# A change to a kernel

A Trainium2 kernel in Tile. Each change is traced through the code before it is run; then its result is given, and at the end why.

## The inputs

From the reference program:

~~~python
D_MODEL = 1024
BATCH = 1
SEQ = 1024
DEPTH = 1
N_MEM = 256
SB_HEADS = 8
SB_HEAD_DIM = 64
SB_WIDTH = SB_HEADS * SB_HEAD_DIM
ML_HEADS = 4
ML_HEAD_DIM = 128
ML_WIDTH = ML_HEADS * ML_HEAD_DIM
ML_CONV = 4
ML_CHUNK = 128
XA_HEADS = 4
XA_HEAD_DIM = 128
XA_WIDTH = XA_HEADS * XA_HEAD_DIM
N_BRANCH = 3
D_FF = 2816
FF_CONV = 3
Q_BLOCK = 128
EPS = 1e-6
IN_SIZES = (SB_WIDTH, SB_WIDTH, SB_WIDTH, ML_WIDTH, ML_WIDTH, ML_WIDTH, ML_WIDTH,
            ML_HEADS, ML_HEADS, XA_WIDTH, N_BRANCH * D_MODEL)
IN_TOTAL = sum(IN_SIZES)
kernel_name = 'stickbreak_mlstm_memxattn_convffn_hybrid'
_drawn_inputs = setup_inputs
def setup_inputs(seed: int = 0) -> dict:
    key = jax.random.key(seed)
    ks = jax.random.split(key, 24)
    def nrm(k, shape, scale):
        return jax.random.normal(k, shape, jnp.float32) * scale
    def gain(k, shape):
        return 1.0 + 0.02 * jax.random.normal(k, shape, jnp.float32)
    return {
        'x': nrm(ks[0], (BATCH, SEQ, D_MODEL), 1.0),
        'mem': nrm(ks[1], (BATCH, N_MEM, D_MODEL), 1.0),
        'g_mix': gain(ks[2], (DEPTH, D_MODEL)),
        'w_in': nrm(ks[3], (DEPTH, D_MODEL, IN_TOTAL), D_MODEL ** -0.5),
        'ml_conv_w': nrm(ks[4], (DEPTH, ML_CONV, 2 * ML_WIDTH), ML_CONV ** -0.5),
        'ml_conv_b': nrm(ks[5], (DEPTH, 2 * ML_WIDTH), 0.01),
        'ml_b_i': nrm(ks[6], (DEPTH, ML_HEADS), 0.1),
        'ml_b_f': jnp.linspace(3.0, 6.0, ML_HEADS, dtype=jnp.float32)[None, :] + nrm(ks[7], (DEPTH, ML_HEADS), 0.1),
        'ml_g_out': gain(ks[8], (DEPTH, ML_HEADS, ML_HEAD_DIM)),
        'g_mem': gain(ks[9], (DEPTH, D_MODEL)),
        'w_mem_kv': nrm(ks[10], (DEPTH, D_MODEL, 2 * XA_WIDTH), D_MODEL ** -0.5),
        'xa_g_q': gain(ks[11], (DEPTH, XA_HEAD_DIM)),
        'xa_g_k': gain(ks[12], (DEPTH, XA_HEAD_DIM)),
        'w_sb_out': nrm(ks[13], (DEPTH, SB_WIDTH, D_MODEL), SB_WIDTH ** -0.5),
        'w_ml_out': nrm(ks[14], (DEPTH, ML_WIDTH, D_MODEL), ML_WIDTH ** -0.5),
        'w_xa_out': nrm(ks[15], (DEPTH, XA_WIDTH, D_MODEL), XA_WIDTH ** -0.5),
        'w_o': nrm(ks[16], (DEPTH, D_MODEL, D_MODEL), D_MODEL ** -0.5),
        'g_ffn': gain(ks[17], (DEPTH, D_MODEL)),
        'w_up': nrm(ks[18], (DEPTH, D_MODEL, 2 * D_FF), D_MODEL ** -0.5),
        'ff_conv_w': nrm(ks[19], (DEPTH, FF_CONV, 2 * D_FF), FF_CONV ** -0.5),
        'ff_conv_b': nrm(ks[20], (DEPTH, 2 * D_FF), 0.01),
        'w_down': nrm(ks[21], (DEPTH, D_FF, D_MODEL), D_FF ** -0.5),
    }
def setup_inputs(seed=0):
    import zlib
    import numpy as np
    out = dict(_drawn_inputs(seed))
    spreads = {}
    factors = {'g_mix': 4.01,
     'ml_conv_b': 64.0,
     'ml_b_i': 200.0,
     'ml_g_out': 96.2,
     'g_mem': 8.0,
     'xa_g_q': 8.0,
     'xa_g_k': 8.0,
     'g_ffn': 13.711,
     'ff_conv_b': 27.327}
    for name, (base, spread) in spreads.items():
        noise = np.random.default_rng([zlib.crc32(name.encode()), seed]).standard_normal(out[name].shape)
        drawn = base * np.exp(spread * noise) if base else spread * noise
        out[name] = __import__('jax').numpy.asarray(drawn.astype(out[name].dtype))
    for name, factor in factors.items():
        out[name] = (out[name] * factor).astype(out[name].dtype)
    return out
~~~

## The kernel

This version passes the check below. Parts that the changes do not touch are left out, as marked.

~~~python
import itertools
import math
from contextlib import ExitStack
import concourse.bass as bass
import concourse.tile as tile
from concourse import mybir
from concourse.masks import make_identity
from concourse._compat import with_exitstack
F32 = mybir.dt.float32
F32R = mybir.dt.float32r
AF = mybir.ActivationFunctionType
ALU = mybir.AluOpType
AX = mybir.AxisListType
PSUM = bass.MemoryType.PSUM
DRAM = bass.MemoryType.DRAM
P = 128
D = 1024
S = 1024
HALF = 512
KT = D // P
NMEM = 256
SBH, SBD = 8, 64
MLH, MLD = 4, 128
XAH, XAD = 4, 128
DFF = 2816
NF = DFF // P
NCH = S // P
EPS = 1e-6
NEG = -1.0
C_GMIX, C_GMEM, C_GFFN, C_CW, C_CB, C_GOUT, C_GQ, C_GK, C_FW, C_FB, C_BI, C_BF, C_END = (
    0, 8, 16, 24, 56, 64, 68, 69, 70, 202, 246, 247, 248)
T_SBQ, T_SBK, T_MLQ, T_MLK, T_MLO, T_XAQ, T_GATE = 0, 4, 8, 12, 16, 20, 24
@with_exitstack
def tile_hybrid_layer(ctx: ExitStack, tc: tile.TileContext, xT, memT, vecs, w_t, w_n, w_kv, w_if,
                      w_br, w_o, w_up, w_dn, outT):
    nc = tc.nc
    const = ctx.enter_context(tc.tile_pool(name="const", bufs=1))
    sb = ctx.enter_context(tc.tile_pool(name="sb", bufs=1))
    mx = ExitStack()
    mlp = mx.enter_context(tc.tile_pool(name="mlp", bufs=1))
    ps = ctx.enter_context(tc.tile_pool(name="ps", bufs=2, space=PSUM))
    px1 = ExitStack()
    psx = [px1.enter_context(tc.tile_pool(name="psx1", bufs=1, space=PSUM))]
    dr = ctx.enter_context(tc.tile_pool(name="dr", bufs=1, space=DRAM))
    uid = [0]
    def nm(s):
        uid[0] += 1
        return f"{s}_{uid[0]}"
    BUFS = {"h": 16, "pg": 16, "U": 5, "y": 2, "sx": 1, "raw": 2, "whi": 2, "wlo": 2, "hf": 4, "me": 2,
            "mw": 4, "sm": 22, "px": 2}
    late = [None]
    def T(shape, tag, dt=F32, bufs=None):
        pool = {"mw": mlp, "mst": mlp, "px": late[0], "sx": late[0]}.get(tag, sb)
        return pool.tile(shape, dt, tag=tag, name=nm(tag), bufs=bufs or BUFS[tag])
    def page(tag="pg", dt=F32):
        return T([P, S], tag, dt)
    def half(dt=F32):
        return T([P, HALF], "hf", dt)
    def wide():
        return T([P, S], "U")
    def two(tag):
        return psx[0].tile([P, 2, HALF], F32, tag=tag, name=nm("ps_" + tag), bufs=1)
    spare = {}
    def small(n, p=P):
        return T([p, n], "sm")
    def bank(tag):
        if tag in ("pj", "pv"):
            return ps.tile([P, HALF], F32, tag=tag, name=nm("ps_" + tag), bufs=2)
        if px1 is not None:
            if not spare.get(tag):
                t = two(tag)
                spare[tag] = [t[:, 1], t[:, 0]]
            return spare[tag].pop()
        return psx[0].tile([P, HALF], F32, tag=tag, name=nm("ps_" + tag), bufs=2)
    def dtile(shape, name):
        return dr.tile(shape, F32, tag=name, name=name)
    def hs(h):
        return slice(h * HALF, (h + 1) * HALF)
    def ts(t):
        return slice(t * P, (t + 1) * P)
    raw_id = T([P, P], "hf")
    make_identity(nc, raw_id)
    ident_r = const.tile([P, P], F32R, tag="ident", name="ident")
    nc.vector.tensor_copy(ident_r, raw_id)
    ident = ident_r.bitcast(F32)
    ones = const.tile([P, P], F32, tag="ones", name="ones")
    nc.vector.memset(ones, 1.0)
    ones_r = const.tile([P, 2], F32R, tag="ones_r", name="ones_r")
    nc.vector.tensor_copy(ones_r, ones[:, :2])
    nhalf = const.tile([P, 8], F32, tag="nhalf", name="nhalf")
    nc.vector.memset(nhalf, -0.5)
    vec = const.tile([P, C_END], F32, tag="vec", name="vec")
    def col(i, n=1):
        return vec[:, i:i + n]
    SOON = 40
    def split(src, hi, lo, eng=None):
        nc.scalar.activation(hi, src, AF.Copy)
        (eng or nc.vector).tensor_sub(lo, src, hi.bitcast(F32))
    def wsplit(src, tag=None, eng=None, raw=None):
        if raw is None:
            raw = T([P, S], "raw")
            nc.sync.dma_start(raw, src)
        hi = T([P, S], tag or "whi", F32R)
        lo = T([P, S], tag or "wlo", F32R)
        split(raw, hi, lo, eng)
        return hi, lo
    def mm3(out, lh, ll, rh, rl, start, stop, more=False):
        nc.tensor.matmul(out, lh, rh, start=start, stop=False, skip_group_check=more)
        nc.tensor.matmul(out, lh, rl, start=False, stop=False, skip_group_check=more)
        nc.tensor.matmul(out, ll, rh, start=False, stop=stop, skip_group_check=more)
    def rstd_cols(ps_cols, n, width):
        c = small(8)[:, :n]
        nc.vector.tensor_scalar(c, ps_cols, 1.0 / width, EPS, op0=ALU.mult, op1=ALU.add)
        r = small(8)[:, :n]
        nc.gpsimd.tensor_tensor(r, c, nhalf[:, :n], op=ALU.pow)
        return r
    def rstd(acc, n):
        nt = n // P
        pc = bank("tr")
        for t in range(nt):
            nc.tensor.matmul(pc[:, t:t + 1], acc[:, ts(t)], ones[:, :1], start=True, stop=True)
        return rstd_cols(pc[:, :nt], nt, D)
    def rstd_rows(acc, n):
        return spread(rstd(acc, n), n // P)
    def spread(r, nt):
        n = nt * P
        dg = half()
        for t in range(nt):
            nc.vector.tensor_scalar(dg[:, ts(t)], ident, r[:, t:t + 1], None, op0=ALU.mult)
        pb = bank("tr")
        nc.tensor.matmul(pb[:, :n], ones, dg[:, :n], start=True, stop=True)
        return pb[:, :n]
# ... lines 133 to 137 left out
    def mem_load(j):
        t = T([P, S], "y")
        mraw.append(t)
        nc.sync.dma_start(t.rearrange("p (k m) -> p k m", k=4), memT[4 * j:4 * j + 4].rearrange("k p m -> p k m"))
        for i in range(4):
            c = slice(i * NMEM, (i + 1) * NMEM)
            nc.scalar.activation(mg[j][:, c], t[:, c], AF.Copy, scale=col(C_GMEM + 4 * j + i))
    mtags = itertools.cycle(("raw", "whi", "wlo"))
    def mem_w(which, b):
        t = T([P, S], next(mtags))
        nc.sync.dma_start(t, w_kv[which, b])
        return t
    gqk = const.tile([P, 1], F32, tag="gqk", name="gqk")
    nc.vector.tensor_mul(gqk, col(C_GQ), col(C_GK))
    xkv_d = dtile([XAH, P, 2, NMEM], "xkv_d")
    def mem_stats():
        for t in mraw:
            nc.scalar.activation(t, t, AF.Square)
        a = mraw[0]
        nc.vector.tensor_add(a, a, mraw[1])
        for n in (512, 256):
            nc.vector.tensor_add(a[:, :n], a[:, :n], a[:, n:2 * n])
        pc = bank("tr")
        for t in range(2):
            nc.tensor.matmul(pc[:, t:t + 1], a[:, ts(t)], ones[:, :1], start=True, stop=True)
        return rstd_cols(pc[:, :2], 2, D)
    def mem_mm(pm, w, b):
        for m in range(2):
            for kk in range(2):
                k = 2 * b + kk
                c = slice((k % 4) * NMEM + m * P, (k % 4) * NMEM + (m + 1) * P)
                nc.tensor.matmul(pm[m], mg[k // 4][:, c], w[:, hs(kk)], start=(k == 0), stop=(k == KT - 1))
# ... lines 170 to 183 left out
    def mem_keys_out(kns):
        for m, kn in enumerate(kns):
            pt = bank("tr")
            for h in range(XAH):
                nc.tensor.transpose(pt[:, ts(h)], kn[:, ts(h)], ident)
            kt = half()
            nc.vector.tensor_scalar(kt, pt, gqk, None, op0=ALU.mult)
            nc.sync.dma_start(xkv_d[:, :, 0, ts(m)].rearrange("h p m -> p h m"), kt.rearrange("p (h m) -> p h m", h=XAH))
    def mem_values(pm, rm):
        for m in range(2):
            v = half()
            nc.scalar.activation(v, pm[m], AF.Copy, scale=rm[:, m:m + 1])
            nc.sync.dma_start(xkv_d[:, :, 1, ts(m)].rearrange("h p v -> p h v"), v.rearrange("p (h v) -> p h v", h=XAH))
# ... lines 197 to 199 left out
    def x_page(h, i):
        t = page()
        nc.sync.dma_start(t.rearrange("p (k r) -> p k r", k=2),
                          xT[2 * i:2 * i + 2, :, hs(h)].rearrange("k p r -> p k r"))
        return t
    def x_stats(xp):
        acc = []
        for i in range(4):
            sq = wide()
            nc.scalar.activation(sq, xp[i], AF.Square)
            acc.append(sq)
            if i:
                nc.vector.tensor_add(acc[0], acc[0], sq)
        a = acc[0][:, hs(0)]
        nc.vector.tensor_add(a, a, acc[0][:, hs(1)])
        return a
    def x_norm(h, xp, rows):
        for j in range(4):
            t = wide()
            for k in (2 * j, 2 * j + 1):
                u = t[:, hs(k % 2)]
                nc.vector.scalar_tensor_tensor(u, xp[j][:, hs(k % 2)], col(C_GMIX + k), rows, op0=ALU.mult, op1=ALU.mult)
                split(u, hh[k][:, hs(h)], hl[k][:, hs(h)])
            nc.sync.dma_start(hn_d[h, j], t)
# ... lines 224 to 238 left out
        src = wraw[:, :, 4 * g:4 * g + 4]
# ... lines 240 to 252 left out
    for b in range(1, 4):
        mem_mm(pv, wv[b], b)
    def proj(src, rh, rl, consume, halves=(1, 0), tag="pj"):
        wh, wl = wsplit(src)
        for h in halves:
            p = bank(tag() if callable(tag) else tag)
            for k in range(KT):
                mm3(p, wh[:, ts(k)], wl[:, ts(k)], rh[k][:, hs(h)], rl[k][:, hs(h)], k == 0, k == KT - 1)
            consume(h, p)
    def proj_in(i, consume):
        proj(w_t[i], hh, hl, consume)
    def proj_chunks(src, consume, halves=(1, 0)):
        with tc.high_priority(offset=SOON):
            wh, wl = wsplit(src)
        for h in halves:
            p = bank("pj")
            for k in range(KT):
                mm3(p, wh[:, ts(k)], wl[:, ts(k)], hh[k][:, hs(h)], hl[k][:, hs(h)], k == 0, k == KT - 1)
                if k in (1, 3, 5):
                    yield
            consume(h, p)
            yield
    def nat_chunks(which, consume, order=range(NCH - 1, -1, -1), ws=(), pauses=(3,)):
        with tc.high_priority(offset=SOON):
            ws = list(ws) + [wsplit(w_n[which, b], None if b < 2 or ws else "pg") for b in range(len(ws), 4)]
        for t in order:
            p = bank("pj")
            for k in range(KT):
                wh, wl = ws[k // 2]
                mm3(p, hh[k][:, ts(t)], hl[k][:, ts(t)], wh[:, hs(k % 2)], wl[:, hs(k % 2)],
                    k == 0, k == KT - 1)
                if k in pauses:
                    yield
            consume(t, p)
            yield
    def sb_qk(p):
        qs = [page(dt=F32R) for _ in range(2)]
        ks = [page(dt=F32R) for _ in range(2)]
        kz = [page(dt=F32R) for _ in range(2)]
        A, B = slice(0, 64), slice(64, 128)
        nc.gpsimd.memset(kz[0][B].bitcast(F32), 0.0)
        nc.gpsimd.memset(kz[1][A].bitcast(F32), 0.0)
        def eq(h, b):
            c = hs(h)
            nc.scalar.activation(qs[0][A, c], b[A], AF.Copy)
            nc.scalar.activation(qs[1][B, c], b[B], AF.Copy)
            nc.vector.tensor_sub(qs[0][B, c], b[A], qs[0][A, c].bitcast(F32))
            nc.vector.tensor_sub(qs[1][A, c], b[B], qs[1][B, c].bitcast(F32))
        def ek(h, b):
            c = hs(h)
            nc.scalar.activation(ks[0][A, c], b[A], AF.Copy)
            nc.scalar.activation(ks[1][B, c], b[B], AF.Copy)
            nc.scalar.activation(ks[0][B, c], b[A], AF.Copy)
            nc.scalar.activation(ks[1][A, c], b[B], AF.Copy)
            nc.vector.tensor_sub(kz[0][A, c], b[A], ks[0][A, c].bitcast(F32))
            nc.vector.tensor_sub(kz[1][B, c], b[B], ks[1][B, c].bitcast(F32))
        return (qs, ks, kz), lambda *a: itertools.chain(proj_chunks(w_t[T_SBQ + p], eq, *a),
                                                        proj_chunks(w_t[T_SBK + p], ek, *a))
    y_d = [dtile([4, P, S], f"y{b}_d") for b in range(3)]
    def store_y(b, j, h, src_ps):
        t = T([P, HALF], "me")
        nc.scalar.activation(t, src_ps, AF.Copy)
        nc.sync.dma_start(y_d[b][j, :, hs(h)], t)
    PIECES = [(rb, o) for rb in range(NCH - 1, -1, -1) for o in range(0, NCH - rb, 4)]
    carry = [None]
    acc_pv = [None]
    def sb_weights(p, st, rb, o):
# ... lines 320 to 323 left out
        for a in range(2):
            nc.tensor.matmul(z[:, a, :w], qs[a][:, ts(rb)], ks[a][:, c], start=True, stop=False)
            nc.tensor.matmul(z[:, a, :w], qs[a][:, ts(rb)], kz[a][:, c], start=False, stop=True)
        f, g = T([P, 2, HALF + 1], "U"), T([P, 2, HALF], "U")
        nc.scalar.activation(f[:, :, 1:w + 1], z[:, :, :w], AF.Sigmoid, scale=-0.125)
        nc.scalar.activation(g[:, :, :w], z[:, :, :w], AF.Sigmoid, scale=0.125)
        if o == 0:
            nc.gpsimd.memset(f[:, :, 0:1], 1.0)
            for t, fill in ((f[:, :, 1:P + 1], 1.0), (g[:, :, :P], 0.0)):
                nc.gpsimd.affine_select(out=t, in_=t, pattern=[[0, 2], [1, P]], compare_op=ALU.is_gt, fill=fill,
                                        base=0, channel_multiplier=-1)
        else:
            nc.vector.tensor_copy(f[:, :, 0:1], carry[0])
        for a in range(2):
            nc.vector.tensor_tensor_scan(f[:, a, 1:w + 1], f[:, a, 1:w + 1], f[:, a, 1:w + 1],
                                         1.0 if o == 0 else f[:, a, 0:1], op0=ALU.mult, op1=ALU.bypass)
        nc.vector.tensor_mul(g[:, :, :w], g[:, :, :w], f[:, :, 0:w])
        carry[0] = f[:, :, w:w + 1]
        return g
    def sb_turn(rb, o, g):
        m = min(4, NCH - rb - o)
        w = m * P
        pt = two("tr")
        for a in range(2):
            for j in range(m):
                nc.tensor.transpose(pt[:, a, ts(j)], g[:, a, ts(j)], ident)
        wt = T([P, 2, HALF], "y")
        nc.scalar.activation(wt[:, :, :w], pt[:, :, :w], AF.Copy)
        return wt
    def sb_apply(p, rb, o, wt):
        nb = NCH - rb
        m = min(4, nb - o)
        if rb % 4 == 3 and o == 0:
            acc_pv[0] = bank("pv")
        pv = acc_pv[0]
        for j in range(m):
            s = rb + o + j
            for a in range(2):
                nc.tensor.matmul(
                    pv[64 * a:64 * a + 64, ts(rb % 4)],
                    sbv[s // 2][:, s % 2, (2 * p + a) * 64:(2 * p + a + 1) * 64],
                    wt[:, a, ts(j)], start=(o + j == 0), stop=(o + j == nb - 1))
        if rb % 4 == 0 and o + 4 >= nb:
            store_y(0, p, rb // 4, pv)
    if_d = dtile([2, MLH, S], "if_d")
    def gates_if():
        for h in (1, 0):
            p = bank("pj")
            for k in range(KT):
                nc.tensor.matmul(p[:100], wif[:, k, :100], hh[k][:, hs(h)], start=(k == 0), stop=False)
                nc.tensor.matmul(p[:100], wif[:, k, :100], hl[k][:, hs(h)], start=False, stop=(k == KT - 1))
            for g in range(2):
                a, b = half(), half()
                nc.scalar.activation(a[:MLH], p[64 + 32 * g:68 + 32 * g], AF.Copy)
                nc.vector.scalar_tensor_tensor(b[:MLH], p[32 * g:32 * g + 4], vec[:MLH, C_BI + g:C_BI + g + 1],
                                               a[:MLH], op0=ALU.add, op1=ALU.add)
                nc.sync.dma_start(if_d[g, :, hs(h)], b[:MLH])
            yield
    st, chunks = sb_qk(0)
    early = []
    for b in range(2):
        raw = T([P, S], "y")
        nc.sync.dma_start(raw, w_n[0, b])
        early.append(wsplit(None, "pg", raw=raw))
    xp[0] = [x_page(0, i) for i in range(4)]
    for _ in chunks((1,)):
        pass
    sbv = {}
    def ev_sbv(t, p):
        if t % 2:
            sbv[t // 2] = T([P, 2, HALF], "pg")
        nc.scalar.activation(sbv[t // 2][:, t % 2, :], p, AF.Copy)
    gif = gates_if()
    next(gif)
    vals = nat_chunks(0, ev_sbv, ws=early)
    for _ in range(2):
        next(vals)
    a = x_stats(xp[0])
    for _ in range(1):
        next(vals)
    r = rstd(a, HALF)
    for _ in range(2):
        next(vals)
    x_norm(0, xp[0], spread(r, 4))
    for _ in range(3):
        next(vals)
    kn = mem_keys(pk, rm)
    mem_values(pv, rm)
    for _ in range(4):
        next(vals)
    mem_keys_out(kn)
    for _ in vals:
        pass
    for _ in itertools.chain(gif, chunks((0,))):
        pass
    R = NCH * MLH
    def suffix(cur, op, ring):
        s = 1
        while s < P:
            nxt = next(ring)
            nc.vector.tensor_tensor(nxt[:, :P - s], cur[:, :P - s], cur[:, s:], op=op)
            nc.vector.tensor_copy(nxt[:, P - s:], cur[:, P - s:])
            cur = nxt
            s *= 2
        return cur
    me_d = dtile([2, R, P], "me_d")
    cols = const.tile([P, 3, R], F32, tag="cols", name="cols")
    def gate_rows():
        boxes = [T([P, MLH, P], "mw") for _ in range(2)]
        gi, gf, e, u, lu, bcur, r6, r7 = (boxes[i // 4][:R, i % 4] for i in range(8))
        for g, t in ((0, gi), (1, gf)):
            nc.sync.dma_start(t, if_d[g].rearrange("h (c t) -> c h t", t=P))
        nc.scalar.activation(e, gf, AF.Abs)
        nc.scalar.activation(e, e, AF.Exp, scale=-1.0)
        nc.vector.tensor_scalar(u, e, 1.0, None, op0=ALU.add)
        nc.scalar.activation(lu, u, AF.Ln)
        nc.vector.scalar_tensor_tensor(e, u, 1.0, e, op0=ALU.subtract, op1=ALU.subtract)
        nc.vector.reciprocal(u, u)
        nc.vector.tensor_mul(e, e, u)
        nc.vector.tensor_sub(lu, lu, e)
        nc.vector.scalar_tensor_tensor(bcur, gf, 0.0, lu, op0=ALU.min, op1=ALU.subtract)
        bcum = suffix(bcur, ALU.add, itertools.cycle((r6, r7)))
        ga = gi
        nc.vector.tensor_sub(ga, gi, bcum)
        amax = suffix(ga, ALU.max, itertools.cycle((e, u)))
        bl_d = dtile([2, R], "bl_d")
        nc.sync.dma_start(bl_d[0].rearrange("(r o) -> r o", o=1), bcum[:, 0:1])
        nc.sync.dma_start(bl_d[1].rearrange("(r o) -> r o", o=1), amax[:, 0:1])
        yield
        last = wide()[:MLH, :16]
        for g in range(2):
            nc.sync.dma_start(last[:, 8 * g:8 * g + 8].rearrange("h (c o) -> h c o", o=1),
                              bl_d[g].rearrange("(c h o) -> h c o", h=MLH, o=1))
        mp = small(8, MLH)
        nc.gpsimd.memset(mp, 0.0)
        for c in range(NCH - 1, 0, -1):
            nc.gpsimd.tensor_scalar(mp[:, c - 1:c], mp[:, c:c + 1], last[:, 8 + c:9 + c], last[:, c:c + 1],
                                    op0=ALU.max, op1=ALU.add)
        mp_d = dtile([NCH, MLH], "mp_d")
        nc.sync.dma_start(mp_d.rearrange("c (h o) -> h c o", o=1), mp.rearrange("h (c o) -> h c o", o=1))
        yield
        mprev = small(1, R)
        nc.sync.dma_start(mprev, mp_d.rearrange("c (h o) -> (c h) o", o=1))
        gm, ge, gw, gfl = gf, lu, bcur, u
        nc.gpsimd.tensor_scalar(gm, amax, mprev, -1.0, op0=ALU.max, op1=ALU.mult)
        nc.scalar.activation(ge, gm, AF.Exp, bias=mprev)
        nc.scalar.activation(gw, ga, AF.Exp, bias=gm[:, 0:1])
        nc.gpsimd.tensor_sub(gfl, gm, bcum)
        nc.scalar.activation(gfl, gfl, AF.Exp)
        nc.sync.dma_start(me_d[0], gm)
        nc.sync.dma_start(me_d[1], ge)
        yield
        pt = bank("tr")
        for i, t in enumerate((ga, gw, gfl)):
            nc.tensor.transpose(pt[:, i * R:(i + 1) * R], t, ident[:R, :R])
        nc.scalar.activation(cols.rearrange("p a r -> p (a r)"), pt[:, :3 * R], AF.Copy)
        yield
    rows_step = gate_rows()
    v_d = dtile([NCH, P, HALF], "v_d")
    def ev_v(t, p):
        v = half()
        nc.scalar.activation(v, p, AF.Copy)
        nc.sync.dma_start(v_d[t], v)
    weights, turned = [], []
    def turn_next():
        p, rb, o, g = weights.pop(0)
        turned.append((p, rb, o, sb_turn(rb, o, g)))
    def apply_two():
        for _ in range(2):
            sb_apply(*turned.pop(0))
    for p in range(4):
        now = st
        if p < 3:
            st, chunks = sb_qk(p + 1)
            chunks = chunks()
        else:
            chunks = nat_chunks(1, ev_v, [0, 1, 2, 3, 7, 6, 5, 4], pauses=(1, 3, 5))
        for n, (rb, o) in enumerate(PIECES):
            g = sb_weights(p, now, rb, o)
            if len(turned) == 2:
                apply_two()
            if len(weights) == 2:
                turn_next()
            weights.append((p, rb, o, g))
            for _ in range(1 if n % 2 == 0 or n in (1, 3) else 2):
                next(chunks, None)
            if (p, n) == (0, 2):
                next(rows_step)
        if p < 3:
            for _ in chunks:
                pass
    apply_two()
    turn_next()
    next(chunks)
    next(chunks)
    turn_next()
    next(chunks)
    next(chunks)
    apply_two()
    spare.clear()
    px1.close()
    px1 = None
    psx[0] = ctx.enter_context(tc.tile_pool(name="psx2", bufs=2, space=PSUM))
    gate_d = dtile([3 * KT, P, S], "gate_d")
    def gate_out(i, h, src, dst):
        nc.scalar.activation(dst, src, AF.Tanh, scale=0.5)
        nc.sync.dma_start(gate_d[i, :, hs(h)], dst)
    cyc = [0, 0, 0, 0]
    LONG, SHORT = ["pj", "tr"], ["pv", "z"]
    RAWS = [itertools.chain(("raw", "raw", "pg"), itertools.repeat("raw")), itertools.repeat("pg")]
    def turn(i, tags):
        cyc[i] += 1
        return tags[cyc[i] % len(tags)]
    def pair(tag):
        t = T([P, 2, HALF], tag, F32R)
        return t[:, 0], t[:, 1]
    def quarter(tag):
        return [pair(tag) for _ in range(4)]
    def qring(src, soon=SOON):
        t = pair(turn(0, ("whi", "wlo")))
        with tc.high_priority(offset=soon):
            split(src, *t)
        return t
    def prod(p, a, b, start=True):
        for k in range(4):
            mm3(p, a[0][:, ts(k)], a[1][:, ts(k)], *b[k], start and k == 0, k == 3, not start)
    def halves(src, tag):
        if tag == "me":
            t = [T([P, HALF], tag) for _ in range(2)]
            for i in range(2):
                nc.sync.dma_start(t[i], src[:, hs(i)])
            return t
        r = T([P, S], tag)
        nc.sync.dma_start(r, src)
        return r[:, hs(0)], r[:, hs(1)]
    def sums(eng, w, s1, s2):
        a1, b1, a2, b2 = w
        eng.tensor_add(s1, a2, b2)
        eng.tensor_sub(a2, a1, a2)
        eng.tensor_sub(s2, s1, a1)
    def seven(w1, w2, x, done, eng=None, ready=None):
        eng = eng or nc.vector
        w, s1, s2 = ready or ((*halves(w1, next(RAWS[0])), *halves(w2, next(RAWS[1]))), None, None)
        a1, b1, a2, b2 = w
        L, p2 = bank(turn(2, LONG)), bank(turn(3, SHORT))
        prod(L, qring(a1), x["au"])
        c1 = wide()
        up, lo = c1[:, hs(1)], c1[:, hs(0)]
        nc.scalar.activation(up, L, AF.Copy)
        prod(p2, qring(b1), x["bu"])
        nc.vector.tensor_add(up, up, p2)
        if not ready:
            s1, s2 = half(), a1
            sums(eng, w, s1, s2)
        yield
        prod(L, qring(s2), x["t2"], False)
        c2 = wide()
        nc.scalar.activation(c2[:, hs(1)], L, AF.Copy)
        R = bank(turn(3, SHORT))
        prod(R, qring(a2), x["t3"])
        yield
        prod(L, qring(s1), x["t1"], False)
        nc.scalar.activation(c2[:, hs(0)], L, AF.Copy)
        nc.vector.tensor_add(c2[:, hs(0)], c2[:, hs(0)], R)
        eng.tensor_sub(b1, b1, s2)
        yield
        prod(L, qring(b1), x["bl"], False)
        nc.scalar.activation(lo, L, AF.Copy)
        done(0, c1)
        prod(R, qring(b2), x["t4"], False)
        nc.vector.tensor_add(c2[:, hs(1)], c2[:, hs(1)], R)
        done(1, c2)
        yield
    def middle(u):
        next(u)
        next(u)
    def staged(units, ahead=1):
        units = list(units)
        live = [u for u in units[:ahead]]
        for u in live:
            next(u)
            yield
        for u in units[:ahead]:
            middle(u)
            yield
        todo = units[ahead:]
        for i, u in enumerate(units):
            new = todo.pop(0) if todo and i >= ahead - 1 else None
            if new:
                next(new)
                yield
            next(u)
            yield
            if new:
                middle(new)
                yield
    def halves_of(k0, h):
        return [(hh[k][:, hs(h)], hl[k][:, hs(h)]) for k in range(k0, k0 + 4)]
    def doubles(*tags):
        d = [[T([P, S], tag, F32R) for _ in range(2)] for tag in (tags[0], tags[-1])]
        return d, [(d[k // 2][0][:, hs(k % 2)], d[k // 2][1][:, hs(k % 2)]) for k in range(4)]
    gx = {"au": halves_of(0, 1), "bu": halves_of(4, 1), "bl": halves_of(4, 0), "t3": halves_of(0, 0)}
    gd = {}
    for n in ("t2", "t1", "t4"):
        gd[n], gx[n] = doubles("pg")
    def gx_part(j):
        au, al, bl, bu = wide(), wide(), wide(), wide()
        for t, h, i in ((au, 1, j), (al, 0, j), (bl, 0, 2 + j), (bu, 1, 2 + j)):
            nc.sync.dma_start(t, hn_d[h, i])
        nc.vector.tensor_sub(al, al, au)
        nc.vector.tensor_sub(bl, bl, al)
        split(bl, *gd["t2"][j])
        nc.vector.tensor_sub(au, bl, au)
        for i in range(2):
            split(au[:, hs(i)], *gx["t3"][2 * j + i])
        split(al, *gd["t1"][j])
        nc.vector.tensor_sub(bu, bu, bl)
        split(bu, *gd["t4"][j])
    def gate_unit(i):
        def done(j, c):
            nc.scalar.activation(c, c, AF.Tanh, scale=0.5)
            nc.sync.dma_start(gate_d[i + j], c)
        return seven(w_t[T_GATE + i], w_t[T_GATE + i + 1], gx, done)
    xq_d = dtile([XAH, P, S], "xq_d")
    ss_d = dtile([XAH, S], "ss_d")
    def xa_q(h0):
        def done(g, c):
            nc.sync.dma_start(xq_d[h0 + g], c)
            sq = T([P, S], "y")
            nc.scalar.activation(sq, c, AF.Square)
            pc = bank("tr")
            for h in (1, 0):
                nc.tensor.matmul(pc[64 * h:64 * h + 1], ones[:, :1], sq[:, hs(h)], start=True, stop=True)
            for h in (1, 0):
                nc.scalar.activation(sq[:1, hs(h)], pc[64 * h:64 * h + 1], AF.Copy)
            nc.sync.dma_start(ss_d[h0 + g:h0 + g + 1], sq[:1])
        return seven(w_t[T_XAQ + h0], w_t[T_XAQ + h0 + 1], gx, done)
    KAP = (0.5, 0.5 / math.sqrt(MLD))
    cw = const.tile([P, 44], F32, tag="cw", name="cw")
# ... lines 663 to 667 left out
    def conv(u, taps, bias, out):
        nc.scalar.activation(out, u, AF.Identity, bias=bias, scale=taps[0])
        for s in range(1, len(taps)):
            nc.vector.scalar_tensor_tensor(out[:, :S - s], u[:, s:], taps[s], out[:, :S - s],
                                           op0=ALU.mult, op1=ALU.add)
    qk_d = dtile([2 * MLH, P, S], "qk_d")
    o_d = dtile([MLH, P, S], "o_d")
    def ml_qk(i):
        def done(g, c):
            j = 4 * g + i
            y = T([P, S], "y")
            conv(c, [cw[:, 4 * j + 3 - s:4 * j + 4 - s] for s in range(4)], cw[:, 32 + j:33 + j], y)
            nc.scalar.activation(c, y, AF.Tanh, scale=0.5 / KAP[g])
            nc.vector.scalar_tensor_tensor(y, c, 1.0, y, op0=ALU.add, op1=ALU.mult)
            nc.sync.dma_start(qk_d[j], y)
        return seven(w_t[T_MLQ + i], w_t[T_MLK + i], gx, done)
    def ml_o(j):
        def done(g, c):
            nc.scalar.activation(c, c, AF.Tanh, scale=0.5)
            nc.vector.tensor_scalar(c, c, 1.0, cw[:, 40 + j + g:41 + j + g], op0=ALU.add, op1=ALU.mult)
            nc.sync.dma_start(o_d[j + g], c)
        return seven(w_t[T_MLO + j], w_t[T_MLO + j + 1], gx, done)
    def ml_load(c):
        qk = T([P, 2, MLH, P], "y")
        for i in range(2):
            nc.sync.dma_start(qk[:, i], qk_d[4 * i:4 * i + 4, :, ts(c)].rearrange("h p t -> p h t"))
        rows = []
        for i in range(2):
            rows.append(T([P, MLH, P], "me"))
            nc.sync.dma_start(rows[i].rearrange("p h t -> p (h t)"),
                              me_d[i, 4 * c:4 * c + 4].rearrange("h t -> (h t)").partition_broadcast(P))
        return qk[:, 0], qk[:, 1], *rows
    def ml_chunk(c, loaded, state, vx, hm, kw):
        q, k, mm, ee = loaded
        heads = range(MLH)
        r0 = 4 * c
        def spread_cols(x):
            return x.unsqueeze(2).to_broadcast([P, MLH, P])
        nc.gpsimd.affine_select(out=mm, in_=mm, pattern=[[0, MLH], [-1, P]], compare_op=ALU.is_ge,
                                fill=-1e30, base=0, channel_multiplier=1)
        for g in range(2):
# ... lines 709 to 713 left out
        dec = small(MLH)
        nc.gpsimd.tensor_copy(dec, ee[:, :, 0])
        nc.vector.tensor_mul(qt, q, ee)
        pz = bank("z").rearrange("p (h t) -> p h t", h=MLH)
# ... lines 718 to 720 left out
        if c > 0:
# ... lines 722 to 724 left out
            nc.vector.tensor_mul(kw, pk, spread_cols(cols[:, 1, r0:r0 + 4]))
        yield
        rd = small(MLH)
        first = state[0] is None
# ... lines 729 to 763 left out
        py = bank("tr").rearrange("p (h t) -> p h t", h=MLH)
# ... lines 765 to 771 left out
    def go(n):
        for _ in range(n):
            next(dense, None)
    for j in range(2):
        gx_part(j)
        for _ in range(6):
# ... lines 778 to 787 left out
    kept = page().rearrange("p (n h t) -> p n h t", n=2, h=MLH)
# ... lines 789 to 808 left out
    def xa_attn(h):
# ... lines 810 to 814 left out
        kvh, kvl = (T([P, 2, NMEM], "mw", F32R) for _ in range(2))
        split(kv, kvh, kvl)
        qw = T([P, S], "y")
        nc.sync.dma_start(qw, xq_d[h])
        for hf in (1, 0):
            qp = page(dt=F32R)
            qh, ql = qp[:, hs(0)], qp[:, hs(1)]
            split(qw[:, hs(hf)], qh, ql)
            pw = wide()
            prs = [pw[:, hs(i)] for i in range(2)]
            for t2 in range(2):
                z = bank("z")
                t0 = 4 * hf + 2 * t2
                for i in range(2):
                    mm3(z[:, i * NMEM:(i + 1) * NMEM], qh[:, ts(2 * t2 + i)], ql[:, ts(2 * t2 + i)],
                        kvh[:, 0], kvl[:, 0], True, True)
                mx, sm = small(2), small(2)
                nc.vector.reduce_max(mx, z.rearrange("p (t m) -> p t m", t=2), axis=AX.X)
                nc.vector.scalar_tensor_tensor(mx, mx, -1.0, rs[:, t0:t0 + 2], op0=ALU.mult, op1=ALU.mult)
                pr = prs[t2]
                for i in range(2):
                    c = slice(i * NMEM, (i + 1) * NMEM)
# ... lines 837 to 839 left out
                for i in range(2):
                    c = slice(i * NMEM, (i + 1) * NMEM)
                    nc.vector.tensor_scalar(pr[:, c], pr[:, c], sm[:, i:i + 1], None, op0=ALU.mult)
            yield
            pTs = []
            for m in range(2):
                pts = bank("tr")
                for t in range(4):
                    nc.tensor.transpose(pts[:, ts(t)],
                                        prs[t // 2][:, t % 2 * NMEM + m * P:t % 2 * NMEM + (m + 1) * P], ident)
                pTs.append((half(F32R), T([P, HALF], "mw", F32R)))
                split(pts, *pTs[m])
            pv = bank("z")
            for m in range(2):
                mm3(pv, kvh[:, 1, ts(m)], kvl[:, 1, ts(m)], *pTs[m], m == 0, m == 1)
            store_y(2, h, hf, pv)
            yield
    xs = [xa_attn(h) for h in range(XAH)]
    for h in range(XAH):
        for _ in range(4):
# ... lines 860 to 862 left out
    for _ in dense:
        pass
    mx.close()
    late[0] = ctx.enter_context(tc.tile_pool(name="late", bufs=1))
    merged = [page() for _ in range(KT)]
    def get_gate(i):
        th = wide()
        nc.sync.dma_start(th, gate_d[i])
        return th
    ths = {i: get_gate(i) for i in range(2)}
    ys = None
    for i in range(3 * KT):
        b, n = i // KT, i % KT
        if n == 0:
            ys = [wsplit(y_d[b][j], "h" if b else "pg") for j in range(4)]
        if n % 2 == 0:
            wh, wl = wsplit(w_br[b, n // 2])
        th = ths.pop(i)
        for h in (1, 0):
# ... lines 882 to 886 left out
            if b == 0:
                nc.vector.scalar_tensor_tensor(dst, t, 1.0, p, op0=ALU.add, op1=ALU.mult)
            else:
                nc.vector.scalar_tensor_tensor(t, t, 1.0, p, op0=ALU.add, op1=ALU.mult)
                nc.vector.tensor_add(dst, dst, t)
        if i + 2 < 3 * KT:
# ... lines 893 to 895 left out
    for h in (1, 0):
        for n in range(KT):
            split(merged[n][:, hs(h)], m_hi[n][:, hs(h)], m_lo[n][:, hs(h)])
    x1_d = dtile([KT, P, S], "x1_d")
    full = [page() for _ in range(4)]
    def h2_upper(rows, x1s, k):
        t = full[k // 2][:, hs(k % 2)]
        nc.vector.scalar_tensor_tensor(t, x1s[k], col(C_GFFN + k), rows, op0=ALU.mult, op1=ALU.mult)
        split(t, *(bau, bbu)[k // 4][k % 4])
    bau, bbu = quarter("pg"), quarter("h")
    diff = [page("h") for _ in range(2)]
    early = None
    for h in (1, 0):
        x1s = []
        acc = half()
        x1p = [wide() if h else T([P, S], ("y", "px")[i // 2]) for i in range(4)]
        def ev(d):
            def f(h, p):
                xr = half()
                nc.sync.dma_start(xr, xT[d, :, hs(h)])
                x1 = x1p[d // 2][:, hs(d % 2)]
                nc.vector.scalar_tensor_tensor(x1, p, 0.5, xr, op0=ALU.mult, op1=ALU.add)
                nc.sync.dma_start(x1_d[d, :, hs(h)], x1)
                x1s.append(x1)
                if d == 0:
                    nc.scalar.activation(acc, x1, AF.Square)
                else:
                    nc.scalar.activation(xr, x1, AF.Square)
                    nc.vector.tensor_add(acc, acc, xr)
                if h == 0 and 0 < d <= 4:
                    nc.scalar.activation(x1s[d - 1], x1s[d - 1], AF.Copy, scale=col(C_GFFN + d - 1))
                if h == 0 and d >= 4:
                    nc.vector.scalar_tensor_tensor(diff[(d - 4) // 2][:, hs(d % 2)], x1, col(C_GFFN + d), x1s[d - 4],
                                                   op0=ALU.mult, op1=ALU.subtract)
            return f
        for d in range(KT):
            if h == 0 and d == 3:
                w = (*halves(w_up[0], "me"), *halves(w_up[NF], "h"))
                early = w, T([P, HALF], "sx"), wide()[:, :HALF]
                sums(nc.gpsimd, *early)
            proj(w_o[d], m_hi, m_lo, ev(d), halves=(h,))
            if h == 0 and d > 0:
                if d == 1:
                    rows = rstd_rows(kept[0], HALF)
                for k in range(KT * (d - 1) // 7, KT * d // 7):
                    h2_upper(rows, kept[1], k)
        kept = (acc, x1s)
    act_d = dtile([NF // 2, 2, P, S], "act_d")
    RAWS[:] = itertools.cycle(("raw", "raw", "px", "px", "me")), itertools.cycle(("h", "pg", "pg", "h"))
    LONG[:], SHORT[:] = ["pj", "tr"], ["pv", "z"]
    def ffn_up(f):
        ys = {}
        def done(g, c):
            i = g * NF + f
            ys[g] = y = T([P, S], "y")
            conv(c, [col(C_FW + 3 * i + 2 - s) for s in range(3)], col(C_FB + i), y)
            if g:
                nc.scalar.activation(y, y, AF.Silu)
                nc.vector.tensor_mul(ys[0], ys[0], y)
                if f // 2 == 5:
                    nc.sync.dma_start(act_d[5, f % 2], ys[0])
                else:
                    nc.sync.dma_start(act_d[f // 2, :, :, hs(f % 2)].rearrange("h p r -> p h r"),
                                      ys[0].rearrange("p (h r) -> p h r", h=2))
        return seven(w_up[f], w_up[NF + f], fx, done, nc.gpsimd if f < 3 else None, early if f == 0 else None)
    fd, fx = {}, {"au": bau, "bu": bbu}
    for n, tags in (("t2", ("h",)), ("t3", ("pg",)), ("t1", ("h",)), ("bl", ("pg",)), ("t4", ("h", "pg"))):
        fd[n], fx[n] = doubles(*tags)
    units = [ffn_up(f) for f in range(NF)]
    rows = rstd_rows(kept[0], HALF)
    first = units[:3]
    for u in first:
        next(u)
    with tc.high_priority(offset=300):
        for j in range(2):
            for i in range(2):
                nc.vector.tensor_mul(diff[j][:, hs(i)], diff[j][:, hs(i)], rows)
            nc.vector.tensor_add(full[j], full[j], diff[j])
            split(full[j], *fd["t2"][j])
        for j in range(2):
            split(diff[j], *fd["t3"][j])
    for u in first[:2]:
        next(u)
    for j in range(2):
        bl = x1p[2 + j]
        for i in range(2):
            nc.vector.scalar_tensor_tensor(bl[:, hs(i)], bl[:, hs(i)], col(C_GFFN + 4 + 2 * j + i), rows,
                                           op0=ALU.mult, op1=ALU.mult)
        nc.vector.tensor_sub(x1p[j], bl, full[j])
        split(x1p[j], *fd["t1"][j])
    for u in first[:2]:
        next(u)
    for j in range(2):
        split(x1p[2 + j], *fd["bl"][j])
        nc.gpsimd.tensor_sub(full[2 + j], full[2 + j], full[j])
        split(full[2 + j], *fd["t4"][j])
    next(first[0])
    middle(first[2])
    next(first[1])
    last = first[2]
    for u in units[3:]:
        next(u)
        next(last)
        middle(u)
        last = u
    next(last)
    NJ, AHEAD = 6, 60
    odd = {}
    def act_load(q, h, j, tag):
        if j < 5:
            t = page(tag)
            nc.sync.dma_start(t, act_d[6 * (1 - q) + j, h])
            return t
        if q not in odd:
            odd[q] = page("pg")
            nc.sync.dma_start(odd[q], act_d[5, 1 - q])
        return odd[q][:, hs(h)]
    wcount = itertools.count()
    def w_load(q, i, j, tag=None):
        tag = tag or ("raw", "px" if len(wc) == 0 else "y")[next(wcount) % 2]
        t = page() if tag == "pg" else T([P, S], tag)
        if j == 5:
            nc.sync.dma_start(t[:, :HALF], w_dn[i, 5][:, hs(1 - q)])
            return t[:, :HALF]
        nc.sync.dma_start(t, w_dn[i, 6 * (1 - q) + j])
        return t
    def splits(src, tags):
        t = [half(F32R) if src.shape[1] == HALF else T([P, S], tag, F32R) for tag in tags]
        split(src, *t)
        return t
    def product(banks, weight, act, start, beside=None, ring=("pg", "h")):
        for j in range(NJ):
            with tc.high_priority(offset=AHEAD):
                wt = splits(weight(j), ("whi", "wlo"))
                ac = splits(act(j), ring)
            if beside:
                beside(j)
            for kk in range(2 if j < 5 else 1):
                for d in range(4):
                    c = slice(kk * HALF + d * P, kk * HALF + (d + 1) * P)
                    mm3(banks[d], wt[0][:, c], wt[1][:, c], ac[0][:, hs(kk)], ac[1][:, hs(kk)],
                        start and j == 0 and kk == 0, j == 5, not start)
    def x1_load(i, h):
        out = []
        for j in range(2):
            t = wide()
            d = 4 * i + 2 * j
            nc.sync.dma_start(t.rearrange("p (k r) -> p k r", k=2), x1_d[d:d + 2, :, hs(h)].rearrange("k p r -> p k r"))
            out += [t[:, hs(0)], t[:, hs(1)]]
        return out
    def grow(o, banks):
        with tc.high_priority(offset=SOON):
            for d in range(4):
                nc.vector.tensor_add(o[d], o[d], banks[d])
    def store(o, i, h):
        for d in range(4):
            nc.sync.dma_start(outT[4 * i + d, :, hs(h)], o[d])
    R = [bank(turn(2, LONG)) for _ in range(4)]
    L = [bank(turn(3, SHORT)) for _ in range(4)]
    au, al, bu, bl, wc = [], [], [], [], []
    def kept_as(lst, t):
        lst.append(t)
        return t
    def lower(j):
        al.append(act_load(0, 0, j, "h"))
        bl.append(act_load(1, 0, j, "h"))
    def beside2(j):
        if j % 2:
            lower(j // 2)
            if j > 1:
                t3(j // 2 - 1)
    def beside1(j):
        if j % 2 == 0:
            lower(3 + j // 2)
            t3(2 + j // 2)
        else:
            t2(j // 2)
        if j == 5:
            t3(5)
    def beside7(j):
        if j % 2 == 0:
            t2(3 + j // 2)
    def t3(j):
        nc.vector.tensor_sub(al[j], bl[j], al[j])
    def t2(j):
        nc.vector.tensor_add(au[j], au[j], al[j])
    def t1(j):
        nc.vector.tensor_sub(al[j], bl[j], au[j])
    def t4(j):
        nc.vector.tensor_sub(bu[j], bu[j], au[j])
        return bu[j]
    def s3(j):
        nc.vector.tensor_sub(wc[j], wc[j], w_load(0, 1, j))
        return wc[j]
    def s2(j):
        nc.vector.tensor_sub(wc[j], w_load(1, 1, j), wc[j])
        return wc[j]
    def s1(j):
        t = w_load(0, 0, j)
        nc.vector.tensor_add(t, t, wc[j])
        return t
    def s4(j):
        t = w_load(1, 0, j)
        nc.vector.tensor_sub(t, t, wc[j])
        return t
    product(R, lambda j: w_load(1, 0, j), lambda j: kept_as(bu, act_load(1, 1, j, "h" if j < 4 else "pg")), True, beside2)
    o1u = x1_load(0, 1)
    grow(o1u, R)
    product(L, lambda j: kept_as(wc, w_load(0, 0, j, "pg")), lambda j: kept_as(au, act_load(0, 1, j, "pg")), True, beside1, ("raw", "y"))
    grow(o1u, L)
    store(o1u, 0, 1)
    product(R, s3, lambda j: al[j], True, beside7)
    o2l = x1_load(1, 0)
    grow(o2l, R)
    product(L, s2, lambda j: au[j], False)
    o2u = x1_load(1, 1)
    grow(o2u, L)
    product(R, lambda j: w_load(1, 1, j), t4, False, t1)
    grow(o2u, R)
    store(o2u, 1, 1)
    product(L, s1, lambda j: al[j], False)
    grow(o2l, L)
    store(o2l, 1, 0)
# ... lines 1119 to 1126 left out
    def tiles(w):
        n = w.shape[1] // P
        return w.reshape(KT, P, n, P).transpose(2, 1, 0, 3).reshape(n, P, KT * P)
    def wide(w):
        return w.reshape(4, 2, P, HALF).transpose(0, 2, 1, 3).reshape(4, P, 2 * HALF)
    def cols(v):
        return v.reshape(-1, P).T
# ... lines 1134 to 1150 left out
    a["w_up"] = tiles(f["w_up"][0])
# ... lines 1152 to 1167 left out
_ARGS = ("xT", "memT", "vecs", "w_t", "w_n", "w_kv", "w_if", "w_br", "w_o", "w_up", "w_dn")
def kernel(**inputs):
# ... lines 1170 to 1175 left out
    for name in _ARGS:
        v = laid[name]
        arrays[f"in_{name}_dram"] = v
        args.append(nc.dram_tensor(f"in_{name}_dram", v.shape, mybir.dt.from_np(v.dtype), kind="ExternalInput").ap())
    args.append(nc.dram_tensor("out_0_dram", (KT, P, S), F32, kind="ExternalOutput").ap())
# ... lines 1181 to 1186 left out
~~~

## The check

Each version is built for the chip and then run in the instruction-level simulator with its race detector on. The run must end, and the outputs must be finite and agree with the reference within bounds. A version can fail by a data race, a semaphore race, a deadlock, NaN or inf, wrong values, a read of memory that it has not written, or a refusal by the build. The simulator fills memory that was never written with NaN and refuses most reads of bytes that still belong to an earlier tile. Tile gives a tile its slot at its first write; tiles of one tag take their slots in the order in which the code first writes them, while other ready work may be reordered; a deadlock over slots is found when the kernel is built.

## Change 1, to the kernel above

~~~diff
--- before.py
+++ after.py
@@ -562,7 +562,7 @@
         eng.tensor_sub(a2, a1, a2)
         eng.tensor_sub(s2, s1, a1)
     def seven(w1, w2, x, done, eng=None, ready=None):
-        eng = eng or nc.vector
+        aside, eng = eng is not None, eng or nc.vector
         w, s1, s2 = ready or ((*halves(w1, next(RAWS[0])), *halves(w2, next(RAWS[1]))), None, None)
         a1, b1, a2, b2 = w
         L, p2 = bank(turn(2, LONG)), bank(turn(3, SHORT))
@@ -572,15 +572,18 @@
         nc.scalar.activation(up, L, AF.Copy)
         prod(p2, qring(b1), x["bu"])
         nc.vector.tensor_add(up, up, p2)
+        if aside:
+            yield
         if not ready:
             s1, s2 = half(), a1
             sums(eng, w, s1, s2)
-        yield
-        prod(L, qring(s2), x["t2"], False)
+        if not aside:
+            yield
+        prod(L, qring(s2, 1000 if ready else SOON), x["t2"], False)
         c2 = wide()
         nc.scalar.activation(c2[:, hs(1)], L, AF.Copy)
         R = bank(turn(3, SHORT))
-        prod(R, qring(a2), x["t3"])
+        prod(R, qring(a2, 1000 if ready else SOON), x["t3"])
         yield
         prod(L, qring(s1), x["t1"], False)
         nc.scalar.activation(c2[:, hs(0)], L, AF.Copy)
@@ -962,10 +965,12 @@
     for n, tags in (("t2", ("h",)), ("t3", ("pg",)), ("t1", ("h",)), ("bl", ("pg",)), ("t4", ("h", "pg"))):
         fd[n], fx[n] = doubles(*tags)
     units = [ffn_up(f) for f in range(NF)]
-    rows = rstd_rows(kept[0], HALF)
     first = units[:3]
-    for u in first:
-        next(u)
+    next(first[0])
+    next(first[1])
+    r = rstd(kept[0], HALF)
+    next(first[2])
+    rows = spread(r, 4)
     with tc.high_priority(offset=300):
         for j in range(2):
             for i in range(2):
~~~

### Trace

1. The hunks, in order.
   - `seven`, head: `aside, eng = eng is not None, eng or nc.vector` adds a flag that is true for `ffn_up(0..2)`, the units given `nc.gpsimd`.
   - `seven`, first yield: for `aside` units it moves ahead of `s1, s2 = half(), a1` and `sums(...)`. This touches tag `hf` and the raw weight tiles.
   - `seven`, `qring(s2, ...)` and `qring(a2, ...)`: the priority offset becomes 1000 for the `ready` unit. This touches tags `whi` and `wlo`.
   - FFN start: `rstd_rows(kept[0], HALF)` used to run before the three first stages. Now the order is units 0 and 1, `rstd`, unit 2, `spread`. This touches PSUM tags `tr`, `pj`, `pv`, `z` and tags `sm`, `hf`.

2. Head of `seven`. The right-hand tuple is evaluated before assignment, so `aside` uses the argument `eng`. For f = 0, 1, 2 it is True; for f = 3 to 21 and all earlier callers it is False. No undefined name arises.

3. Moved yield. Does each generator keep its number of stages? An `aside` unit yields before `sums`, and the second yield is guarded by `if not aside`. One yield results either way, and `next`/`middle` counts still match. For f = 0, `ready` supplies `s1, s2` at the start, so both names exist before `qring(s2)`. For f = 1 and 2 they are assigned in the second stage by `s1, s2 = half(), a1`, before `qring(s2, ...)`. `sums` overwrites `a2` and `a1`. The first stage reads `a1` in `qring(a1)` earlier in program order, so Tile records the write-after-read. GpSimd sees only SBUF tiles here, which is legal. Closed.

4. Priority 1000. Could the early split read something unwritten? `split(src, *t)` for f = 0 reads `early`'s tiles, written by `sums(nc.gpsimd, *early)` and the loads. Priority changes readiness order among ready work, while dependencies remain, and tiles of one tag keep code order. The ring order of `whi`/`wlo` is a1, b1 for three units, then s2, a2 of unit 0, as in the code. Closed for data.

5. FFN start: which PSUM tags are taken? After `px1 = None`, `bank("tr")` allocates from `psx2` with `bufs=2`; `bank("pj")` also has two slots. Each unit takes `L = bank(turn(2, LONG))`, with `LONG = ["pj", "tr"]` and `turn` incrementing first. An odd count gives `tr`, an even one `pj`.

   Count of earlier `seven` units:
   - gates: 24 tiles, two per unit, 12 units
   - `xa_q`: 4 heads, two per unit, 2 units
   - `ml_qk(i)`: i = 0 to 3, 4 units
   - `ml_o`: 2 units

   The total is 20. The calls that build these units are partly left out, but the sizes of `gate_d`, `xq_d`, `qk_d` and `o_d` fix the work. The merge loop's bank line is also left out; if it used `turn(2, ...)` once per half it would add 48, which keeps the parity. So `cyc[2]` is taken as 20 here. Unit 0 gets 21, `tr`; unit 1 gets 22, `pj`; unit 2 gets 23, `tr`.

6. `SHORT` banks. Each unit's `p2` is finished within its first stage by `nc.vector.tensor_add(up, up, p2)`, and the first three alternate over `pv` and `z`, two slots each. They free without `rows`. Closed.

7. Tag `tr` in the new order, by first write:
   - unit 0's `L`: first written by `prod(L, qring(a1), x["au"])`. Slot 0.
   - `pc` in `rstd`: `pc = bank("tr")`, written by four matmuls on `acc`. Slot 1. Its last reader is the `tensor_scalar` in `rstd_cols`, so slot 1 comes free.
   - unit 2's `L`, from `next(first[2])`. Slot 1.
   - `pb` in `spread`: `pb = bank("tr")`, written by `nc.tensor.matmul(pb[:, :n], ones, dg[:, :n], ...)`. It needs a third live slot, and there are two.

   Question: can slot 0 or slot 1 be released before `pb` is written?

8. Unit 0's `L`. It is accumulated by `prod(L, qring(s2...), x["t2"], False)`, then `x["t1"]`, then `x["bl"]`, and its last access is `nc.scalar.activation(lo, L, AF.Copy)` in the fourth stage. `x["t2"]` is `fx["t2"]`, whose tiles are written by `split(full[j], *fd["t2"][j])`. `full[j]` there follows `tensor_add(full[j], full[j], diff[j])`, and `diff[j]` follows `tensor_mul(diff[j][:, hs(i)], diff[j][:, hs(i)], rows)`. `rows` is `pb`. So the release of slot 0 waits for the matmul that writes `pb`.

9. Unit 2's `L`. Its later stages read the same `x["t2"]`, `x["t1"]` and `x["bl"]`, so its release also waits for `rows`. Unit 1's `pj` slot is no help to tag `tr`.

10. Could reordering place `pb` ahead of unit 2's `L`? Both carry tag `tr`, and tiles of one tag are first written in code order: `next(first[2])` stands before `rows = spread(r, 4)`. Priority does not alter that. The cycle is: `pb` waits for a `tr` slot, both slots wait for the `t2` products, and those wait for `pb`.

11. Check against the old order, as a count that must agree. There the `tr` sequence was `pc`, `pb`, unit 0, unit 2. `pc` frees by `rstd_cols`. `pb` frees after the `rows` readers on `diff` and `x1p`, none of which needs a unit's product. Unit 2's first stage may then merely start late. That closes without a cycle, so the two-slot count agrees with the passing code.

12. Remaining places. `r` is a `small(8)` slice written by GpSimd before the `ident` scalings in `spread`; tag `sm` has 22 slots, and few such tiles are live here. `dg` takes one of four `hf` slots; `acc` of `kept` holds another until the `rstd` matmuls, and the halves of units 1 and 2 now come after `dg`. No second fault is seen there.

13. Weighing. The stage rearrangement and priorities hold on data order. The split of `rstd_rows` around `next(first[2])` puts a third live tile into a two-slot PSUM tag, with both holders depending on that tile. Given the count of step 5, this holds on every schedule and should be found when slots are assigned at build. An odd count of earlier turns in unseen lines would give `pj`, `tr`, `pj` and remove the cycle; that is the remaining doubt. The forecast is a slot deadlock.

Verdict before the run: it deadlocks (chance of passing: 12 in 100).

### Result

The version deadlocked.

~~~text
DeadlockException: Deadlock detected!
Tile raw_1523_9505 (needed by I-9506, InstDMACopy from kernel.py::557) is waiting for a slot of tag 'raw' of pool 'sb' (bufs=2); all of that tag's slots are held by raw_1427_8717, raw_1437_8765.
Tile px_1471_9092 (needed by I-9093, InstDMACopy from kernel.py::557) is waiting for a slot of tag 'px' of pool 'late' (bufs=2); all of that tag's slots are held by px_1350_8305, px_1351_8306.
Tile me_1506_9367 (needed by I-9369, InstDMACopy from kernel.py::554) is waiting for a slot of tag 'me' of pool 'sb' (bufs=2); all of that tag's slots are held by me_1373_8442, me_1505_9366.
Tile wlo_1455_8905 (needed by I-8906, InstActivation from kernel.py::97) is waiting for a slot of tag 'wlo' of pool 'sb' (bufs=2); all of that tag's slots are held by wlo_1446_8825, wlo_1451_8862.
Tile ps_tr_1445_8809 (needed by I-8810, InstMatmult from kernel.py::131) is waiting for a slot of tag 'tr' of pool 'psx2' (bufs=2); all of that tag's slots are held by ps_tr_1422_8682, ps_tr_1439_8769.
Tile whi_1456_8923 (needed by I-8924, InstActivation from kernel.py::97) is waiting for a slot of tag 'whi' of pool 'sb' (bufs=2); all of that tag's slots are held by whi_1449_8843, whi_1454_8880.
If the tiles on a line above must be live at the same time, raise bufs= for their tag or give some of them another tag.
  line 1186, in kernel: with tile.TileContext(nc) as tc:
~~~

## Trying a fix

Steps 7 to 10 found it. In the message `ps_tr_1445`, the `pb` of `spread`, waits in 'tr' (bufs=2) behind `ps_tr_1422` and `ps_tr_1439`, the `L` banks of units 0 and 2; the other waits follow. A repair can give `pb` another slot; 'pj' holds only unit 1's `L`.

~~~diff
--- before.py
+++ after.py
@@ -123,10 +123,10 @@
     def rstd_rows(acc, n):
         return spread(rstd(acc, n), n // P)
-    def spread(r, nt):
+    def spread(r, nt, tag="tr"):
         n = nt * P
         dg = half()
         for t in range(nt):
             nc.vector.tensor_scalar(dg[:, ts(t)], ident, r[:, t:t + 1], None, op0=ALU.mult)
-        pb = bank("tr")
+        pb = bank(tag)
         nc.tensor.matmul(pb[:, :n], ones, dg[:, :n], start=True, stop=True)
         return pb[:, :n]
@@ -971,5 +971,5 @@
     r = rstd(kept[0], HALF)
     next(first[2])
-    rows = spread(r, 4)
+    rows = spread(r, 4, "pj")
     with tc.high_priority(offset=300):
         for j in range(2):
~~~

Tag 'pj' has two slots: unit 1's `L` holds one, and the `proj` banks before it are released by their consumers, so `pb` gets the other. The readers of `rows` work in place on `diff` and `x1p` and need no product, so it is released before unit 3's `L`. PSUM size stays the same. The remaining risk is a second shortage, in 'U', 'hf' or 'pg', hidden so far; their first-write order shows none. Chance of passing: 86 in 100.

The patched version passed the check.

The run confirms that the patched version builds without the cycle and passes the check; it was not run on a chip. The patch cures the fault for the check and gives up no part of the change: unit 2's first stage still stands before `spread`. The new sharing is that unit 3's `L` may wait in `pj` for the readers of `rows`. Calling `spread` before `next(first[2])` would be another place to mend, at the cost of making unit 2's `L` wait for those readers. The moved yield and the priority of 1000 were not tested alone.

## Why change 1 failed

The deciding rule comes from the check's text: tiles of one tag are first written in code order, so a tile cannot pass an earlier one of its tag, and a slot comes free only after its holder's last use. Before the change, `pc` and `pb` came in `tr` ahead of the `L` banks of units 0 and 2, and the readers of `rows` needed no unit's product, so both slots could be freed.

On a chip. The build stops while the instructions are being ordered, so no program exists and nothing reaches a chip.

The trace in hindsight. Steps 7 to 10 decided it and hold. Step 5 rested on left-out lines for the parity of the turns; the holders settle it, since an odd count of earlier turns would have put units 0 and 2 in `pj`. The pass of the patched version, in which only the tag of `pb` differs, bears out that this tile closed the cycle, and that the other waits listed came from it. The two slots of `pj` sufficed, and no second fault showed.

To carry over. When a change moves the first write of a tile, in PSUM or SBUF, past the first writes of other tiles of its tag, list that tag's first writes in code order and check whether every slot's holder needs the moved tile, directly or through another wait, before it can be released. Work out rotating tags such as `turn(2, LONG)` with the real counter value.
